# A change to a kernel

A Trainium2 kernel in Tile. Each change is traced through the code before it is run; then its result is given, and at the end why.

## The inputs

From the reference program:

~~~python
D_MODEL = 2048
BATCH = 1
SEQ = 512
DEPTH = 1
PLE_DIM = 256
SG_HEADS = 4
SG_HEAD_DIM = 128
SG_WIDTH = SG_HEADS * SG_HEAD_DIM
SG_CHUNK = 128
SC_GROUPS = 4
SC_GROUP_DIM = 128
SC_WIDTH = SC_GROUPS * SC_GROUP_DIM
SC_KERNEL = 3
GDN_HEADS = 8
GDN_HEAD_DIM = 128
GDN_WIDTH = GDN_HEADS * GDN_HEAD_DIM
GDN_CONV = 4
GDN_CHUNK = 64
MIX_WIDTH = SG_WIDTH + SC_WIDTH + GDN_WIDTH
D_FF = 4 * D_MODEL
EPS = 1e-6
IN_SIZES = (2 * SG_WIDTH, 3 * SC_WIDTH, 3 * GDN_WIDTH, GDN_WIDTH, GDN_HEADS, GDN_HEADS)
IN_COLS = int(sum(IN_SIZES))
IN_SPLITS = [int(s) for s in np.cumsum(IN_SIZES)[:-1]]
kernel_name = "hybrid_sgu_shortconv_gdn_block"
_first_inputs = setup_inputs
_narrow_inputs = setup_inputs
~~~

The reference program's inputs, by name, type and shape:

~~~text
x: float32 [1, 512, 2048]
p: float32 [1, 1, 512, 256]
norm_mix: float32 [1, 2048]
w_in: float32 [1, 2048, 6672]
sg_ln_g: float32 [1, 512]
sg_ln_b: float32 [1, 512]
sg_w: float32 [1, 4, 128, 128]
sg_b: float32 [1, 4, 128]
sc_conv: float32 [1, 3, 512]
gdn_conv: float32 [1, 4, 3072]
gdn_a_log: float32 [1, 8]
gdn_dt_bias: float32 [1, 8]
gdn_norm: float32 [1, 128]
out_norm_a: float32 [1, 512]
out_norm_b: float32 [1, 512]
w_o: float32 [1, 2048, 2048]
norm_ffn: float32 [1, 2048]
w_ff1: float32 [1, 2048, 8192]
w_ff2: float32 [1, 8192, 2048]
norm_ple: float32 [1, 2048]
w_ple_gate: float32 [1, 2048, 2048]
w_ple_proj: float32 [1, 256, 2048]
norm_final: float32 [2048]
~~~

## The kernel

This version passes the check below. Parts that the changes do not touch are left out, as marked.

~~~python
from contextlib import ExitStack
import numpy as np
import concourse.bass as bass
import concourse.tile as tile
from concourse import mybir
from concourse.masks import make_identity
from concourse._compat import with_exitstack
F32 = mybir.dt.float32
F32R = mybir.dt.float32r
BF16 = mybir.dt.bfloat16
U8 = mybir.dt.uint8
AF = mybir.ActivationFunctionType
ALU = mybir.AluOpType
AX = mybir.AxisListType
PSUM = bass.MemoryType.PSUM
P = 128
S = 512
NT = S // P
D = 2048
KD = D // P
DFF = 8192
H = 8
EPS = 1e-6
SG0, SC0, QKV0, Z0, AB0 = 0, 1024, 2560, 5632, 6656
NLEV = 7
WAIT = 16
# ... lines 27 to 35 stand in the diff
    j = np.arange(P)[None, :]
    low = np.zeros((P, P), np.float32)
    for l in range(NLEV):
        b = 1 << l
        low[((i // (2 * b)) == (j // (2 * b))) & ((i & b) != 0) & ((j & b) == 0)] = l + 1
    return low
@with_exitstack
def hybrid_block(ctx: ExitStack, tc: tile.TileContext, x, p, norm_mix, w_in, sg_ln_g, sg_ln_b, sg_w,
                 sg_b, sc_conv, gdn_conv, gdn_a_log, gdn_dt_bias, gdn_norm, out_norm_a, out_norm_b,
                 w_o, norm_ffn, w_ff1, w_ff2, norm_ple, w_ple_gate, w_ple_proj, norm_final,
                 lev_masks, out):
    nc = tc.nc
    x, p = x[0], p[0, 0]
    norm_mix, w_in, sg_ln_g, sg_ln_b, sg_w, sg_b = (a[0] for a in (norm_mix, w_in, sg_ln_g, sg_ln_b, sg_w, sg_b))
    sc_conv, gdn_conv = sc_conv[0], gdn_conv[0]
    w_o, w_ff1, w_ff2, w_ple_gate, w_ple_proj = (a[0] for a in (w_o, w_ff1, w_ff2, w_ple_gate, w_ple_proj))
    out = out[0]
    const = ctx.enter_context(tc.tile_pool(name="const", bufs=1))
# ... lines 54 to 60 stand in the diff
    sgctx = ExitStack()
    uvp = sgctx.enter_context(tc.tile_pool(name="uvp", bufs=1))
    uvg = uvp.tile([P, NT, 1024], F32, name="uvg")
    xctx = ExitStack()
    xp = xctx.enter_context(tc.tile_pool(name="xp", bufs=1))
    xt = [xp.tile([P, D], F32, name=f"x{tt}") for tt in range(NT)]
    gm = xp.tile([P, D], F32, name="gm")
    junk = xp.tile([P, D], BF16, name="junk")
    rh, rl = (r2.tile([P, KD, 256], F32R, name="r2") for _ in range(2))
    first = [(512, 240), (AB0, 16)]
    raw0 = uvg.rearrange("q a (b c) -> q (a b) c", c=256)
    nc.sync.dma_start(gm[:1], norm_mix.unsqueeze(0))
    for tt in range(NT):
        nc.sync.dma_start(xt[tt], x[tt * P:(tt + 1) * P])
        ks = slice(4 * tt, 4 * tt + 4)
        o = 0
        for c0, c in first:
            nc.sync.dma_start(raw0[:, ks, o:o + c],
                              w_in[4 * tt * P:(4 * tt + 4) * P, c0:c0 + c].rearrange("(a q) c -> q a c", q=P))
            o += c
    ident = const.tile([P, P], F32, name="ident")
    make_identity(nc, ident)
# ... lines 83 to 93 left out
    nc.scalar.activation(warm, eps, AF.Square)
# ... lines 95 to 104 left out
    for nm, src in (("gcw", gdn_conv.rearrange("j (g q) -> (j g) q", q=P)),
                    ("scw", sc_conv.rearrange("j (g q) -> (j g) q", q=P)),
                    ("ona", out_norm_a.rearrange("o (g q) -> (o g) q", q=P)),
                    ("onb", out_norm_b.rearrange("o (g q) -> (o g) q", q=P)),
                    ("gno", gdn_norm), ("sgb", sg_b)):
        n = src.shape[0]
        nc.scalar.dma_start(rows[r0:r0 + n], src)
        cols[nm] = (r0, n)
        r0 += n
    nrows = r0
    rows2 = gs.tile([2 * KD, P], F32, name="rows2")
    for i, src in enumerate((norm_ffn, norm_ple)):
        nc.scalar.dma_start(rows2[i * KD:(i + 1) * KD], src.rearrange("o (g q) -> (o g) q", q=P))
    alog = gs.tile([P, H], F32, name="alog")
    nc.scalar.dma_start(alog, gdn_a_log.broadcast_to([P, H]))
    dtb = gs.tile([P, H], F32, name="dtb")
    nc.scalar.dma_start(dtb, gdn_dt_bias.broadcast_to([P, H]))
    def rstd(dst, ssq, n, count):
        ms = small.tile([P, n], F32, name="rs_ms")
        nc.vector.tensor_scalar(ms, ssq, 1.0 / count, EPS, ALU.mult, ALU.add)
        nc.gpsimd.tensor_tensor(dst, ms, mhalf[:, :n], ALU.pow)
    def bc(ap, n):
# ... lines 127 to 152 stand in the diff
        o = 0
        for c0, c in segs:
            parts.append((lambda v, o=o, c=c: v[:, :, o:o + c],
                          wdram[k0 * P:(k0 + kc) * P, c0:c0 + c].rearrange("(a q) c -> q a c", q=P)))
            o += c
        return parts
    ahead = [0]
    bg = []
    def later(gen, wait=PUMP):
        bg.append([gen, wait])
    def step(entry):
        try:
            entry[1] = next(entry[0]) or PUMP
        except StopIteration:
            bg.remove(entry)
    def pump():
        for entry in list(bg):
            step(entry)
    def drain():
        while bg:
            pump()
    def tick():
        for entry in list(bg):
# ... lines 176 to 179 left out
        nc.tensor.matmul(ps, ah, bh, start=start, stop=False)
        nc.tensor.matmul(ps, ah, bl, start=False, stop=False)
        nc.tensor.matmul(ps, al, bh, start=False, stop=stop)
    def split(dh, dl, src, scale=None):
        if scale is None:
            nc.scalar.copy(dh, src)
            nc.vector.tensor_tensor(dl, src, dh.bitcast(F32), ALU.subtract)
        else:
            nc.scalar.activation(dh, src, AF.Copy, scale=scale)
            nc.vector.scalar_tensor_tensor(dl, src, scale, dh.bitcast(F32), ALU.mult, ALU.subtract)
    def transpose_split(pool, tag, src, th, tl, kt, tt):
        ps = pool.tile([P, 4, P], F32, name=tag)
        for q in range(4):
            nc.tensor.transpose(ps[:, q], src[:, q * P:(q + 1) * P], ident)
        split(th[:, kt:kt + 4, tt * P:(tt + 1) * P], tl[:, kt:kt + 4, tt * P:(tt + 1) * P], ps)
    pp = ctx
    pd = pp.enter_context(tc.tile_pool(name="pd", bufs=4, space=PSUM))
    pg = pp.enter_context(tc.tile_pool(name="pg", bufs=4, space=PSUM))
    XH = r1.tile([P, KD, S], F32R, name="XH")
    XL = r1.tile([P, KD, S], F32R, name="XL")
    def mix(k):
        return mixH[k // 8][:, k % 8], mixL[k // 8][:, k % 8]
    def token_major(wdram, segs, xh, xl, nk, psums, kc, order=None):
        n = sum(c for _, c in segs)
        order = order or range(0, nk, kc)
        for i, k0 in enumerate(order):
            wh, wl = wload((kc, n), seg_parts(wdram, segs, k0, kc))
            for a in range(kc):
                k = k0 + a
                for tt in range(NT):
                    ts = slice(tt * P, (tt + 1) * P)
                    mm3(psums[tt][:, :n], xh(k)[:, ts], xl(k)[:, ts], wh[:, a], wl[:, a],
                        i == 0 and a == 0, i == len(order) - 1 and a == kc - 1)
                    tick()
    def feature_major(src, nb, nk, kc, psums):
        for k0 in range(0, nk, kc):
            wh, wl = wload((kc, nb, P), src(k0, kc))
            for a in range(kc):
                k = k0 + a
                for b in range(nb):
                    ps = psums[b]
                    nc.tensor.matmul(ps, wh[:, a, b], XH[:, k], start=k == 0, stop=False)
                    nc.tensor.matmul(ps, wl[:, a, b], XH[:, k], start=False, stop=False)
                    nc.tensor.matmul(ps, wh[:, a, b], XL[:, k], start=False, stop=k == nk - 1)
                    tick()
    def col_blocks(w, cols):
        def src(k0, kc):
            return [(lambda v, b=b: v[:, :, b], w[k0 * P:(k0 + kc) * P, c:c + P].rearrange("(a q) c -> q a c", q=P))
                    for b, c in enumerate(cols)]
        return src
    ab = gs.tile([P, NT, 16], F32, name="ab")
    def gelu(tt, ps, segs):
        o = 0
        for c0, c in segs:
            nc.scalar.activation(uvg[:, tt, c0:c0 + c], ps[:, o:o + c], AF.Gelu_apprx_tanh)
            o += c
    for c in range(4):
        ps = pd.tile([P, 512], F32, name="d")
        nc.tensor.matmul(ps, ones[:1], gm[:1, c * 512:(c + 1) * 512], start=True, stop=True)
        nc.vector.tensor_copy(gm[:, c * 512:(c + 1) * 512], ps)
    for tt in range(NT):
        xv = xt[tt]
        ssq = small.tile([P, 1], F32, name="xssq")
        nc.scalar.activation(junk, xv, AF.Square, accum_out=ssq)
        rs = small.tile([P, 1], F32, name="xrs")
        rstd(rs, ssq, 1, D)
        for k in range(0, KD, 4):
            xs = xv[:, k * P:(k + 4) * P]
            nc.vector.scalar_tensor_tensor(xs, xs, rs, gm[:, k * P:(k + 4) * P], ALU.mult, ALU.mult)
        ks = slice(4 * tt, 4 * tt + 4)
        nc.scalar.copy(rh[:, ks], raw0[:, ks])
        nc.vector.tensor_tensor(rl[:, ks], raw0[:, ks], rh[:, ks].bitcast(F32), ALU.subtract)
        for k in range(0, KD, 4):
            transpose_split(pg, "g", xv[:, k * P:(k + 4) * P], XH, XL, k, tt)
    for tt in range(NT):
        ps = pd.tile([P, 512], F32, name="d")
        ts = slice(tt * P, (tt + 1) * P)
        for k in range(KD):
            mm3(ps[:, :256], XH[:, k, ts], XL[:, k, ts], rh[:, k], rl[:, k], k == 0, k == KD - 1)
# ... lines 259 to 261 left out
    ps = pg.tile([P, P], F32, name="g")
    nc.tensor.transpose(ps[:, :nrows], rows[:nrows], ident[:nrows, :nrows])
    ccol = gs.tile([P, P], F32, name="ccol")
    nc.vector.tensor_copy(ccol[:, :nrows], ps[:, :nrows])
    ps = pg.tile([P, P], F32, name="g")
    nc.tensor.transpose(ps[:, :2 * KD], rows2, ident[:2 * KD, :2 * KD])
    gcol = const.tile([P, 2 * KD], F32, name="gcol")
    nc.vector.tensor_copy(gcol, ps[:, :2 * KD])
    def cslice(nm):
        r0, n = cols[nm]
        return ccol[:, r0:r0 + n]
    ona, onb, gno, sgb = (cslice(nm) for nm in ("ona", "onb", "gno", "sgb"))
# ... lines 274 to 296 left out
    atd = [dram.tile([NT * (P + 1), P], F32, name=f"at{h}") for h in range(H)]
    td = [dram.tile([NT * (P + 1), P], F32, name=f"td{h}") for h in range(H)]
    nb = NT * P // BASE
    betad = dram.tile([S, H], F32, name="betad")
# ... lines 301 to 305 left out
    def prep():
        nc.vector.tensor_tensor(sp, av, mid(dtb, NT), ALU.add)
        nc.scalar.activation(t1, sp, AF.Abs)
        nc.scalar.activation(t1, t1, AF.Exp, scale=-1.0)
        nc.scalar.activation(t2, bv, AF.Exp, scale=-1.0)
        nc.scalar.activation(nea, alog, AF.Exp)
        nc.vector.tensor_scalar(t2, t2, 1.0, None, ALU.add)
# ... lines 313 to 315 left out
        nc.vector.tensor_scalar(t2, t1, 1.0, None, ALU.add)
        nc.scalar.activation(g, t2, AF.Ln)
        nc.vector.tensor_scalar(t2, t2, -1.0, None, ALU.add)
# ... lines 319 to 324 left out
        nc.vector.scalar_tensor_tensor(g, sp, 0.0, g, ALU.max, ALU.add)
        nc.vector.scalar_tensor_tensor(g, g, -1.0, mid(nea, NT), ALU.mult, ALU.mult)
        for _ in range(8):
            yield
        ps = pg.tile([P, 3, NT * H], F32, name="g")
# ... lines 330 to 335 left out
        nc.vector.tensor_tensor(gl, g, gh.bitcast(F32), ALU.subtract)
# ... lines 337 to 341 left out
        for h in range(H + 1):
            if h < H:
                gms[h] = [sg.tile([P, NT, P], F32R, name="gm" + nm, bufs=2) for nm in "hl"]
                for eng, t, v in zip((nc.gpsimd, nc.vector), gms[h], (gh, gl)):
                    eng.tensor_tensor(t, mid(triu, NT), bc(v[:, :, h].bitcast(F32), P), ALU.mult)
            if h:
                ps = pg.tile([P, NT, P], F32, name="g")
                for i, t in enumerate(gms[h - 1]):
# ... lines 350 to 354 left out
            yield
            if h % 2:
                yield
    sg = sgctx.enter_context(tc.tile_pool(name="sg", bufs=1))
    lng = sg.tile([P, 512], F32, name="lng")
    nc.scalar.dma_start(lng, sg_ln_g.unsqueeze(0).broadcast_to([P, 512]))
    lnb = sg.tile([P, 512], F32, name="lnb")
    nc.scalar.dma_start(lnb, sg_ln_b.unsqueeze(0).broadcast_to([P, 512]))
# ... lines 363 to 365 left out
    for h in range(4):
        nc.tensor.transpose(swps[:, h], sw[:, h], ident)
    swT = sg.tile([P, 4, P], F32, name="swT")
    nc.vector.tensor_tensor(swT, swps, mid(triu, 4), ALU.mult)
    mixH = [r2.tile([P, 8, S], F32R, name="r2")]
    mixL = [r2.tile([P, 8, S], F32R, name="r2")]
    vn = sg.tile([P, NT, 512], F32, name="vn")
    def ln():
        for tt in range(NT):
            v = uvg[:, tt, 512:].rearrange("q (h d) -> q h d", h=4)
            mu = sg.tile([P, 4], F32, name="mu", bufs=2)
            nc.vector.tensor_reduce(mu, v, AX.X, ALU.add)
            nc.vector.tensor_scalar(mu, mu, 1.0 / P, None, ALU.mult)
            vc = vn[:, tt].rearrange("q (h d) -> q h d", h=4)
            nc.vector.tensor_tensor(vc, v, bc(mu, P), ALU.subtract)
            sq = sg.tile([P, 4, P], F32, name="sgsq", bufs=2)
            nc.scalar.activation(sq, vc, AF.Square)
            var = sg.tile([P, 4], F32, name="var", bufs=2)
            nc.vector.tensor_reduce(var, sq, AX.X, ALU.add)
            rs = sg.tile([P, 4], F32, name="sgrs", bufs=2)
            rstd(rs, var, 4, P)
            nc.vector.tensor_tensor(vc, vc, bc(rs, P), ALU.mult)
            nc.vector.tensor_tensor(vn[:, tt], vn[:, tt], lng, ALU.mult)
            nc.vector.tensor_tensor(vn[:, tt], vn[:, tt], lnb, ALU.add)
            yield
            yield
            yield
# ... lines 393 to 399 stand in the diff
    drain()
# ... lines 401 to 407 stand in the diff
        yas = {}
        for i in range(4 + 3):
            if i < 4:
                hs = slice(i * P, (i + 1) * P)
                ps = pg.tile([P, NT, P], F32, name="g")
                nc.tensor.matmul(ps, swT[:, i], vn[:, :, hs], start=True, stop=True)
                ya = yas[i] = sg.tile([P, NT, P], F32, name="ya", bufs=4)
                nc.vector.scalar_tensor_tensor(ya, ps, sgb[:, i:i + 1], uvg[:, :, hs], ALU.add, ALU.mult)
                sq = sg.tile([P, 4, P], F32, name="sgsq", bufs=2)
                nc.scalar.activation(sq, ya, AF.Square)
                var = sg.tile([P, 4], F32, name="var", bufs=2)
                nc.vector.tensor_reduce(var, sq, AX.X, ALU.add)
                rs = sg.tile([P, 4], F32, name="sgrs", bufs=2)
                rstd(rs, var, 4, P)
                nc.vector.tensor_tensor(ya, ya, bc(rs, P), ALU.mult)
            if i >= 3:
                ps = pg.tile([P, NT, P], F32, name="g")
                for tt in range(NT):
                    nc.tensor.transpose(ps[:, tt], yas[i - 3][:, tt], ident)
                mh, ml = mix(i - 3)
                split(mh, ml, ps.rearrange("q a b -> q (a b)"), ona[:, i - 3:i - 2])
            yield
    mixd = [dram.tile([P, S], F32, name=f"mix{h}") for h in range(H)]
    gctx = ExitStack()
    if True:
        def conv(dst, src, taps, n, c):
            nc.scalar.activation(dst, src, AF.Copy, scale=taps[:, n - 1, c:c + 1])
            for j in range(1, n):
                nc.vector.scalar_tensor_tensor(dst[:, j:], src[:, :S - j], taps[:, n - 1 - j, c:c + 1], dst[:, j:],
                                               ALU.mult, ALU.add)
        def to_token(src):
            ps = pg.tile([P, NT, P], F32, name="g")
            for n in range(NT):
                nc.tensor.transpose(ps[:, n], src[:, n * P:(n + 1) * P], ident)
# ... lines 442 to 444 left out
        def ssq_of(src, nm, junk=None):
            r = gd.tile([P, NT], F32, name=nm, bufs=2)
            for n in range(NT):
                nc.scalar.activation(src[:, n] if junk is None else junk[:, n], src[:, n], AF.Square,
                                     accum_out=r[:, n:n + 1])
            return r
        def front(c, nm, ps):
            a = gd.tile([P, S], F32, name="f" + nm, bufs=1 if nm == "v" else 2)
            conv(a, ps, gcw, 4, c["h"] + {"q": 0, "k": 8, "v": 16}[nm])
            nc.scalar.activation(a, a, AF.Silu)
            c[nm] = a
        def gate_z(c, ps):
            c["z"] = gd.tile([P, S], F32, name="zs", bufs=2)
            nc.scalar.activation(c["z"], ps, AF.Silu)
        def gdn(c):
# ... lines 460 to 463 left out
            yield Y[0]
# ... lines 465 to 473 left out
            yield Y[1]
# ... lines 475 to 487 left out
            yield Y[2]
# ... lines 489 to 493 left out
            yield Y[3]
# ... lines 495 to 501 left out
            bd = blk[:]
            bd = bass.AP(tensor=bd.tensor, offset=bd.offset, ap=[list(bd.ap[0]), [BASE + 1, BASE]])
            nc.vector.tensor_scalar(rb, bd, EPS, None, ALU.add)
# ... lines 505 to 509 left out
            for j in range(BASE - 1):
                m = BASE - 1 - j
                pr = gd.tile([nb, BASE, BASE], F32, name="tbp", bufs=2)
                nc.gpsimd.tensor_tensor(pr[:, :m, :j + 1], blk[:, j, j + 1:].unsqueeze(2).broadcast_to([nb, m, j + 1]),
                                        tb[:, j, :j + 1].unsqueeze(1).broadcast_to([nb, m, j + 1]), ALU.mult)
                nc.gpsimd.tensor_tensor(tb[:, j + 1:, :j + 1], tb[:, j + 1:, :j + 1], pr[:, :m, :j + 1], ALU.add)
            nc.sync.dma_start(diag(td[h]), tb)
            while "v" not in f:
                yield 1
            yield Y[4]
# ... lines 520 to 522 left out
            yield WAIT
            while h and not done[h - 1]:
                yield 1
# ... lines 526 to 528 left out
            yield Y[5]
            nc.scalar.copy(U, back(T))
            for l in range(BASE.bit_length() - 1, NLEV):
                yield Y[6]
# ... lines 533 to 537 left out
                yield Y[7]
                ps = pg.tile([P, NT, P], F32, name="g")
                if l < NLEV - 1:
# ... lines 541 to 543 left out
                    yield Y[8]
                    nc.scalar.copy(U, back(T))
                else:
                    for n in range(NT):
                        nc.tensor.matmul(ps[:, n], pr[:, n], U[:, n], start=True, stop=True)
                    nc.scalar.copy(U[:P // 2, :, P // 2:], ps[:P // 2, :, P // 2:])
            o = gd.tile([P, NT, P], F32, name="o")
            st = None
            for n in range(NT):
                ks, qs = f["k"][:, n * P:(n + 1) * P], f["q"][:, n * P:(n + 1) * P]
                yield Y[9]
                if n:
                    ps = pg.tile([P, P], F32, name="g")
                    nc.tensor.matmul(ps, ks, st, start=True, stop=True)
                    w = gd.tile([P, P], F32, name="w")
                    nc.vector.scalar_tensor_tensor(w, ps, nber[:, n:n + 1], vb[:, n], ALU.mult, ALU.add)
                else:
                    w = vb[:, 0]
                if n:
                    yield Y[10]
# ... lines 564 to 566 left out
                nc.scalar.copy(vw, ps)
                if n < NT - 1:
                    vt = gd.tile([P, P], F32, name="vt")
                    nc.vector.tensor_scalar(vt, ps, etr[:, n:n + 1], None, ALU.mult)
                    yield Y[11]
# ... lines 572 to 574 left out
                    if n:
                        nc.vector.scalar_tensor_tensor(st2, st, el[:, n:n + 1], ps, ALU.mult, ALU.add)
                    else:
                        nc.vector.tensor_copy(st2, ps)
                if n:
                    ps = pg.tile([P, P], F32, name="g")
                    nc.tensor.matmul(ps, qs, st, start=True, stop=True)
                    nc.scalar.activation(o[:, n], ps, AF.Copy, scale=eg[:, n:n + 1])
                ps = pg.tile([P, P], F32, name="g")
                nc.tensor.matmul(ps, inT[:, n], vw, start=True, stop=True)
                if n:
                    nc.vector.tensor_tensor(o[:, n], o[:, n], ps, ALU.add)
# ... lines 587 to 590 left out
            oss = ssq_of(o, "oss", junk=gd.tile([P, NT, P], F32, name="pr"))
            cc = gd.tile([P, NT], F32, name="cc", bufs=2)
            nc.vector.tensor_tensor(cc, qrs, qrs, ALU.mult)
            nc.vector.tensor_tensor(cc, cc, oss, ALU.mult)
            ors = gd.tile([P, NT], F32, name="ors", bufs=2)
            rstd(ors, cc, NT, P)
            nc.vector.tensor_tensor(ors, ors, qrs, ALU.mult)
            nc.vector.tensor_tensor(o, o, bc(ors, P), ALU.mult)
            yield Y[12]
            ps = back(o)
            zs = f["z"]
            nc.vector.scalar_tensor_tensor(zs, ps.rearrange("q a b -> q (a b)"), gno, zs, ALU.mult, ALU.mult)
            nc.sync.dma_start(mixd[h], zs)
            done[h] = True
        done = [False] * H
        gd = None
        for h in range(H):
            c = {"h": h}
            ps = [pd.tile([P, S], F32, name="d") for _ in range(2)]
# ... lines 610 to 616 stand in the diff
                sct = tc.tile_pool(name="sct", bufs=1, side="right")
                sc = sct.__enter__()
                gd = gctx.enter_context(tc.tile_pool(name="gd", bufs=1))
            while h > 1 and not done[h - 2]:
                pump()
            front(c, "k", ps[0])
# ... lines 623 to 629 stand in the diff
            t = sc.tile([P, S], F32, name="st", bufs=2)
            nc.scalar.copy(t, ps[1])
            nc.vector.tensor_tensor(t, t, ps[2], ALU.mult)
            y = sc.tile([P, S], F32, name="sy")
            conv(y, t, scw, 3, gi)
            nc.vector.tensor_tensor(y, y, ps[0], ALU.mult)
            sq = sc.tile([P, S], F32, name="st", bufs=2)
            nc.scalar.activation(sq, y, AF.Square)
            for _ in range(4):
                yield
            sps = pg.tile([P, S], F32, name="g")
            nc.tensor.matmul(sps, ones, sq, start=True, stop=True)
            rs = sc.tile([P, S], F32, name="st", bufs=2)
            nc.scalar.activation(rs, sps, AF.Sqrt, bias=eps, scale=1.0 / P)
            nc.vector.reciprocal(rs, rs)
            nc.vector.tensor_tensor(y, y, rs, ALU.mult)
            mh, ml = mix(4 + gi)
            split(mh, ml, y, onb[:, gi:gi + 1])
        for gi in range(4):
            ps = [pd.tile([P, S], F32, name="d") for _ in range(3)]
            feature_major(col_blocks(w_in, [SC0 + 512 * i + gi * P for i in range(3)]), 3, KD, 2, ps)
            if gi == 1:
                drain()
                gctx.close()
                r2b = ctx.enter_context(tc.tile_pool(name="r2b", bufs=2))
                res = ctx.enter_context(tc.tile_pool(name="res", bufs=1))
# ... lines 656 to 662 stand in the diff
            next(gen)
            later(gen)
    hs = []
    def load_residual():
        yield from ()
        sct.__exit__(None, None, None)
        gsp.__exit__(None, None, None)
        hp = ctx.enter_context(tc.tile_pool(name="hp", bufs=1))
        for tt in range(NT):
            t = hp.tile([P, D], F32, name=f"h{tt}")
            nc.scalar.dma_start(t, x[tt * P:(tt + 1) * P])
            hs.append(t)
    def chain(*gens):
        for gen in gens:
            yield from gen
    last = bg.pop()
    later(chain(last[0], load_residual()), last[1])
    XH = r1.tile([P, KD, S], F32R, name="XH")
    XL = r1.tile([P, KD, S], F32R, name="XL")
    sets = [0]
    def banks(n=NT):
        pool, nm = ((pd, "d"), (pg, "g"))[sets[0] % 2]
        sets[0] += 1
        return [pool.tile([P, 512], F32, name=nm) for _ in range(n)], pool, nm
    def accumulate(tt, c, ps, scale=None):
        hc = hs[tt][:, c * 512:(c + 1) * 512]
        if scale is None:
            nc.vector.tensor_tensor(hc, hc, ps, ALU.add)
        else:
# ... lines 692 to 698 stand in the diff
        ps = pool.tile([P, S], F32, name=nm)
        for tt in range(NT):
# ... lines 701 to 721 stand in the diff
            nc.scalar.activation(ps[tt], hc, AF.Square, accum_out=ss[:, tt, c:c + 1])
        def rest():
            for j in (2 * c, 2 * c + 1):
                if g0 == 0 and j in FAST:
                    fast_tiles(j, pool, nm)
                    yield
                    yield
                else:
                    for k in (2 * j, 2 * j + 1):
                        plain_tile(k, pool, nm, g0)
                        yield
        later(rest())
    def rcols(ss, nm):
        s1 = res.tile([P, NT], F32, name=nm + "s")
        nc.vector.tensor_reduce(s1, ss, AX.X, ALU.add)
        r = res.tile([P, NT], F32, name=nm)
        rstd(r, s1, NT, D)
        return r
    ss = res.tile([P, NT, 4], F32, name="ss1")
    extra = {}
    for part in (1, 0):
# ... lines 743 to 749 stand in the diff
                for tt in range(NT):
# ... lines 751 to 770 stand in the diff
            for tt in range(NT):
                nc.tensor.transpose(ps[:, tt], ptok[:, tt], ident)
            split(pH[:, k], pL[:, k], ps.rearrange("q a b -> q (a b)"))
            yield
    ss2 = res.tile([P, NT, 4], F32, name="ss2")
    def pair_combos(v):
        b = v.rearrange("q (a b) -> q a b", b=P)
# ... lines 778 to 813 stand in the diff
                k = 2 * j + a
                for b, dst in ((0, ba), (1, bd)):
                    for h0, h1 in ((0, HS), (HS, S)) if i == 0 and a == 0 and b else ((0, S),):
                        nc.tensor.matmul(dst.rearrange("q a b -> q (a b)")[:, h0:h1], wh[:, a, b], XH[:, k, h0:h1],
                                         start=False, stop=False)
                    nc.tensor.matmul(dst, wl[:, a, b], XH[:, k], start=False, stop=False)
# ... lines 820 to 834 stand in the diff
              for t, o in ((hb[0], 0), (hb[0], 8), (hb[1], 0))]
    def up():
        for g in range(2 * NCH):
            yield from up_group(g, *((pg, "g") if g == 1 else (pd, "d")))
    def down(ch, c):
        ps, pool, nm = banks() if ch == NCH - 1 else ([pg.tile([P, 512], F32, name="g") for _ in range(NT)], pg, "g")
        for half in range(2):
            hh, hl = hidden[(2 * ch + half) % 3]
            k0 = 4 * ch + 2 * half
            wh, wl = wload((2, 512), seg_parts(w_ff2, [(c * 512, 512)], k0, 2))
            for a in range(2):
                for tt in range(NT):
                    ts = slice(tt * P, (tt + 1) * P)
                    mm3(ps[tt], hh[:, a, ts], hl[:, a, ts], wh[:, a], wl[:, a], not half and a == 0, half == 1 and a == 1)
                    tick()
            if half and ch < NCH - 1:
                for tt in range(NT):
                    accumulate(tt, c, ps[tt], rf)
# ... lines 853 to 869 stand in the diff
        for _ in down(NCH - 1, c):
            pass
        if c == 1:
            pk = r2b.tile([P, 8, S], F32R, name="r2")
            pH, pL = pk[:, 0:2], pk[:, 2:4]
            entry = bg.pop()
            later(chain(entry[0], load_p(pd, "d")), entry[1])
    rp = res.tile([P, NT], F32, name="rp")
    def scale_cols():
        s1 = res.tile([P, NT], F32, name="rps")
        nc.vector.tensor_reduce(s1, ss2, AX.X, ALU.add)
        rstd(rp, s1, NT, D)
        yield
    later(scale_cols())
    ss = res.tile([P, NT, 5], F32, name="ss3")
# ... lines 885 to 891 stand in the diff
        pj = pjs[:, (c0 // 512) % 2, tt, c0 % 512:c0 % 512 + n]
        hc = hs[tt][:, c0:c0 + n]
        nc.scalar.activation(ps[:, :n], ps[:, :n], AF.Sigmoid, scale=rp[:, tt:tt + 1])
        nc.vector.tensor_tensor(pj, pj, ps[:, :n], ALU.mult)
        nc.vector.tensor_tensor(hc, hc, pj, ALU.add)
        nc.scalar.activation(ps[:, :n], hc, AF.Square, accum_out=ss[:, tt, i:i + 1])
        nc.vector.tensor_tensor(hc, hc, gr[:, c0 % 512:c0 % 512 + n], ALU.mult)
    xh, xl = lambda k: XH[:, k], lambda k: XL[:, k]
    ple(0)
    ple(1)
    for c0, n, i in ((0, 512, 0), (512, 512, 1), (1024, 512, 2), (1536, 256, 3)):
        if i in (1, 2):
# ... lines 904 to 917 stand in the diff
        for k in range(KD):
            mm3(ps[tt][:, :256], xh(k)[:, ts], xl(k)[:, ts], rh[:, k], rl[:, k], k == 0, k == KD - 1)
        finish(tt, 1792, 256, 4, ps[tt], gr)
        s1 = small.tile([P, 1], F32, name="fs")
        nc.vector.tensor_reduce(s1, ss[:, tt], AX.X, ALU.add)
        rr = small.tile([P, 1], F32, name="fr")
        rstd(rr, s1, 1, D)
        ht = hs[tt]
        nc.scalar.activation(ht[:, :768], ht[:, :768], AF.Copy, scale=rr)
        nc.sync.dma_start(out[tt * P:(tt + 1) * P, :768], ht[:, :768])
        nc.vector.tensor_scalar(ht[:, 768:], ht[:, 768:], rr, None, ALU.mult)
        nc.scalar.dma_start(out[tt * P:(tt + 1) * P, 768:], ht[:, 768:])
_INS = ['x', 'p', 'norm_mix', 'w_in', 'sg_ln_g', 'sg_ln_b', 'sg_w', 'sg_b', 'sc_conv', 'gdn_conv',
        'gdn_a_log', 'gdn_dt_bias', 'gdn_norm', 'out_norm_a', 'out_norm_b', 'w_o', 'norm_ffn', 'w_ff1',
        'w_ff2', 'norm_ple', 'w_ple_gate', 'w_ple_proj', 'norm_final']
_OUTS = [((1, 512, 2048), 'float32')]
def kernel(**inputs):
    import concourse.bacc as bacc
    from concourse.bass_utils import run_bass_kernel_spmd
# ... lines 937 to 939 left out
    for name, a in named:
        arrays[f"in_{name}_dram"] = a
        args.append(nc.dram_tensor(f"in_{name}_dram", a.shape, mybir.dt.from_np(a.dtype), kind="ExternalInput").ap())
    for i, (shape, dtype) in enumerate(_OUTS):
        args.append(nc.dram_tensor(f"out_{i}_dram", shape, mybir.dt.from_np(np.dtype(dtype)), kind="ExternalOutput").ap())
# ... lines 945 to 948 left out
~~~

## The check

Each version is built for the chip and then run in the instruction-level simulator with its race detector on. The run must end, and the outputs must be finite and agree with the reference within bounds. A version can fail by a data race, a semaphore race, a deadlock, NaN or inf, wrong values, a read of memory that it has not written, or a refusal by the build. The simulator fills memory that was never written with NaN and refuses most reads of bytes that still belong to an earlier tile. Tile gives a tile its slot at its first write; tiles of one tag take their slots in the order in which the code first writes them, while other ready work may be reordered; a deadlock over slots is found when the kernel is built.

## Change 1, to the kernel above

~~~diff
--- before.py
+++ after.py
@@ -27,9 +27,16 @@
 Y = (13, 1, 3, 3, 9, 6, 4, 3, 3, 1, 3, 4, 12)
 BASE = 16
 PUMP = 3
+GLOW = (0,)
+ILOW = (1, 3, 5, 7)
+RING = 2816
+KC1 = 1
+KC2 = 2
+KC3 = 1
 HS = S // 2
-FAST = (0, 1, 2, 3, 4, 6)
-PLAIN = (5, 7)
+FAST = (0, 1, 2, 3, 4, 5, 6, 7)
+PLAIN = ()
+NXR = 8
 AHEAD1 = 200
 def block_levels():
     i = np.arange(P)[:, None]
@@ -54,7 +61,9 @@
     dram = ctx.enter_context(tc.tile_pool(name="dram", bufs=1, space=bass.MemoryType.DRAM))
     r1 = ctx.enter_context(tc.tile_pool(name="r1", bufs=1))
     r2 = ctx.enter_context(tc.tile_pool(name="r2", bufs=2))
-    wst = ctx.enter_context(tc.tile_pool(name="wst", bufs=3))
+    wst = ctx.enter_context(tc.tile_pool(name="wst", bufs=1))
+    ring = [wst.tile([P, RING], dt, name=nm) for nm, dt in (("wraw", F32), ("wh", F32R), ("wl", F32R))]
+    spot = [0]
     small = ctx.enter_context(tc.tile_pool(name="small", bufs=2))
     gsp = tc.tile_pool(name="gs", bufs=1, side="right")
     gs = gsp.__enter__()
@@ -127,26 +136,30 @@
         return ap.unsqueeze(2).broadcast_to([ap.shape[0], ap.shape[1], n])
     def mid(ap, n):
         return ap.unsqueeze(1).broadcast_to([ap.shape[0], n, ap.shape[1]])
-    def wload(shape, parts, dst=None, combine=None):
+    def place(n):
+        at = spot[0] if spot[0] + n <= RING else 0
+        spot[0] = at + n
+        return at
+    def wload(shape, parts, dst=None, combine=None, low=nc.vector):
         n = int(np.prod(shape))
+        at = place(n)
         def view(t):
-            t = t[:, :n]
+            t = t[:, at:at + n]
             if len(shape) == 1:
                 return t
             if len(shape) == 2:
                 return t.rearrange("q (a b) -> q a b", a=shape[0])
             return t.rearrange("q (a b c) -> q a b c", a=shape[0], b=shape[1])
-        raw = wst.tile([P, 1024], F32, name="wraw")
+        rv = view(ring[0])
         if dst is None:
-            dst = view(wst.tile([P, 1024], F32R, name="wh")), view(wst.tile([P, 1024], F32R, name="wl"))
-        rv = view(raw)
+            dst = view(ring[1]), view(ring[2])
         with tc.high_priority(offset=ahead[0]):
             for sel, src in parts:
                 nc.sync.dma_start(sel(rv), src)
             if combine:
                 combine(rv)
             nc.scalar.copy(dst[0], rv)
-            nc.vector.tensor_tensor(dst[1], rv, dst[0].bitcast(F32), ALU.subtract)
+            low.tensor_tensor(dst[1], rv, dst[0].bitcast(F32), ALU.subtract)
         return dst
     def seg_parts(wdram, segs, k0, kc):
         parts = []
@@ -393,7 +406,7 @@
     later(prep())
     ps = [pd.tile([P, 512], F32, name="d") for _ in range(NT)]
     segs = [(752, 272), (0, 120)]
-    token_major(w_in, segs, lambda k: XH[:, k], lambda k: XL[:, k], KD, ps, 2)
+    token_major(w_in, segs, lambda k: XH[:, k], lambda k: XL[:, k], KD, ps, KC1)
     for tt in range(NT):
         gelu(tt, ps[tt], segs)
     ahead[0] = 2000
@@ -401,7 +414,7 @@
     later(ln())
     ps = [pg.tile([P, 512], F32, name="g") for _ in range(NT)]
     segs = [(120, 392)]
-    token_major(w_in, segs, lambda k: XH[:, k], lambda k: XL[:, k], KD, ps, 2)
+    token_major(w_in, segs, lambda k: XH[:, k], lambda k: XL[:, k], KD, ps, KC1)
     for tt in range(NT):
         gelu(tt, ps[tt], segs)
     def sgu():
@@ -610,7 +623,7 @@
             if h == 0:
                 drain()
                 later(sgu())
-            feature_major(col_blocks(w_in, [QKV0 + 1024 + h * P, QKV0 + h * P]), 2, KD, 4, ps)
+            feature_major(col_blocks(w_in, [QKV0 + 1024 + h * P, QKV0 + h * P]), 2, KD, KC2, ps)
             if h == 0:
                 drain()
                 sgctx.close()
@@ -623,7 +636,7 @@
             front(c, "q", ps[1])
             later(gdn(c))
             ps = [pd.tile([P, S], F32, name="d") for _ in range(2)]
-            feature_major(col_blocks(w_in, [QKV0 + 2048 + h * P, Z0 + h * P]), 2, KD, 4, ps)
+            feature_major(col_blocks(w_in, [QKV0 + 2048 + h * P, Z0 + h * P]), 2, KD, KC2, ps)
             front(c, "v", ps[0])
             gate_z(c, ps[1])
         def short_conv(gi, ps):
@@ -656,7 +669,9 @@
                 mixH.append(r2b.tile([P, 8, S], F32R, name="r2"))
                 mixL.append(r2b.tile([P, 8, S], F32R, name="r2"))
                 for h in range(H):
-                    mt = res.tile([P, S], F32, name="xa" if h % 2 else "xs")
+                    if h % 2 == 0:
+                        mt2 = res.tile([P, 4, HS], F32, name="xs").rearrange("q (t a) b -> q t (a b)", t=2)
+                    mt = mt2[:, h % 2]
                     nc.sync.dma_start(mt, mixd[h])
                     split(*mix(8 + h), mt)
             gen = short_conv(gi, ps)
@@ -692,7 +707,7 @@
             nc.vector.scalar_tensor_tensor(hc, ps, scale[:, tt:tt + 1], hc, ALU.mult, ALU.add)
         return hc
     def grow(src, c):
-        t = res.tile([P, 512], F32, name="xs")
+        t = res.tile([P, 4, HS], F32, name="xs")[:, :2].rearrange("q a b -> q (a b)")
         nc.scalar.dma_start(t, src[:, c * 512:(c + 1) * 512].broadcast_to([P, 512]))
         return t
     def plain_tile(k, pool, nm, g0):
@@ -701,21 +716,37 @@
             nc.tensor.transpose(ps[:, tt * P:(tt + 1) * P], hs[tt][:, k * P:(k + 1) * P], ident)
         split(XH[:, k], XL[:, k], ps, gcol[:, g0 + k:g0 + k + 1])
     def fast_tiles(j, pool, nm):
-        xa = res.tile([P, 2, 2, HS], F32, name="xa")
-        for i in range(2):
-            k = 2 * j + i
-            ps = pool.tile([P, S], F32, name=nm)
+        ps = []
+        for k in (2 * j, 2 * j + 1):
+            t = pool.tile([P, S], F32, name=nm)
             for tt in range(NT):
-                nc.tensor.transpose(ps[:, tt * P:(tt + 1) * P], hs[tt][:, k * P:(k + 1) * P], ident)
-            nc.scalar.activation(xa[:, i], ps.rearrange("q (a b) -> q a b", a=2), AF.Copy, scale=gcol[:, k:k + 1])
-        xs = res.tile([P, 3, HS], F32, name="xs")
-        nc.vector.tensor_tensor(xs[:, 0], xa[:, 0, 1], xa[:, 1, 1], ALU.add)
-        nc.vector.tensor_tensor(xs[:, 1], xs[:, 0], xa[:, 0, 0], ALU.subtract)
-        nc.vector.tensor_tensor(xs[:, 2], xa[:, 1, 0], xs[:, 1], ALU.subtract)
-        nc.vector.tensor_tensor(xa[:, 0, 1], xa[:, 0, 0], xa[:, 0, 1], ALU.subtract)
-        ks = slice(2 * j, 2 * j + 2)
-        split(XH[:, ks], XL[:, ks], xa.rearrange("q a b c -> q a (b c)"))
-        split(*extra[j], xs)
+                nc.tensor.transpose(t[:, tt * P:(tt + 1) * P], hs[tt][:, k * P:(k + 1) * P], ident)
+            ps.append(t)
+        g = [gcol[:, k:k + 1] for k in (2 * j, 2 * j + 1)]
+        xs = res.tile([P, 4, HS], F32, name="xs")
+        lo, hi = slice(0, HS), slice(HS, S)
+        def fma(dst, i, half, other, op):
+            nc.vector.scalar_tensor_tensor(dst, ps[i][:, half], g[i], other, ALU.mult, op)
+        nc.scalar.activation(xs[:, 3], ps[0][:, hi], AF.Copy, scale=g[0])
+        fma(xs[:, 0], 1, hi, xs[:, 3], ALU.add)
+        fma(xs[:, 1], 0, lo, xs[:, 0], ALU.subtract)
+        fma(xs[:, 2], 1, lo, xs[:, 1], ALU.add)
+        fma(xs[:, 3], 0, lo, xs[:, 3], ALU.subtract)
+        k = 2 * j
+        split(XH[:, k, lo], XL[:, k, lo], ps[0][:, lo], g[0])
+        split(XH[:, k + 1], XL[:, k + 1], ps[1], g[1])
+        split(XH[:, k, hi], XL[:, k, hi], xs[:, 3])
+        for parts, low in zip(extra[j], (False, True)):
+            o = 0
+            for i, t in enumerate(parts):
+                n = t.shape[1]
+                if low:
+                    hi_ = high[i] if len(high) == len(parts) else high[0][:, o:o + n]
+                    nc.vector.tensor_tensor(t, xs[:, o:o + n], hi_.bitcast(F32), ALU.subtract)
+                else:
+                    nc.scalar.copy(t, xs[:, o:o + n])
+                o += n
+            high = parts
     def residual(c, ps, pool, nm, ss, g0, scale=None):
         for tt in range(NT):
             hc = accumulate(tt, c, ps[tt], scale)
@@ -743,7 +774,7 @@
         for c in range(4):
             ps, pool, nm = banks()
             token_major(w_o[part * 1024:(part + 1) * 1024], [(c * 512, 512)], lambda k: mix(8 * part + k)[0],
-                        lambda k: mix(8 * part + k)[1], 8, ps, 2)
+                        lambda k: mix(8 * part + k)[1], 8, ps, KC3)
             if part and c == 0:
                 drain()
             if part:
@@ -751,20 +782,28 @@
                     accumulate(tt, c, ps[tt])
                 if c == 3:
                     xb = [r2b.tile([P, 16, HS], F32R, name="r2") for _ in range(2)]
-                    for i in range(4):
-                        o = 6 * (i % 2)
-                        extra[FAST[i]] = xb[i // 2][:, o:o + 3], xb[i // 2][:, o + 3:o + 6]
-                    extra[FAST[4]] = xb[0][:, 12:15], xb[1][:, 12:15]
+                    xr = res.tile([P, NXR, HS], F32R, name="xr")
+                    three = [t[:, i:i + 3] for t in xb for i in range(0, 15, 3)] + [xr[:, i:i + 3] for i in range(0, NXR - 2, 3)]
+                    one = [xb[0][:, 15:], xb[1][:, 15:]] + [xr[:, i:i + 1] for i in range(NXR // 3 * 3, NXR)]
+                    for j in FAST[:5]:
+                        extra[j] = [three.pop(0)], [three.pop(0)]
+                    if len(three) > 1:
+                        extra[FAST[5]] = [three.pop(0)], [three.pop(0)]
+                    else:
+                        extra[FAST[5]] = [three.pop(0)], [one.pop(0) for _ in range(3)]
             else:
                 if c == 3:
                     hb = [r2.tile([P, 16, HS], F32R, name="r2") for _ in range(2)]
-                    extra[FAST[5]] = hb[1][:, 8:11], hb[1][:, 11:14]
+                    extra[FAST[6]] = [hb[1][:, 8:11]], [hb[1][:, 11:14]]
+                    one += [hb[1][:, 14:15], hb[1][:, 15:]]
+                    for j in FAST[7:]:
+                        extra[j] = [one.pop(0) for _ in range(3)], [one.pop(0) for _ in range(3)]
                 residual(c, ps, pool, nm, ss, 0)
     rf = rcols(ss, "rf")
     nc.vector.tensor_tensor(rf, rf, rf, ALU.mult)
     def load_p(pool, nm):
         for k in range(2):
-            ptok = res.tile([P, NT, P], F32, name="xa")
+            ptok = res.tile([P, 4, HS], F32, name="xs")[:, :2].rearrange("q a (b c) -> q (a b) c", b=2)
             nc.scalar.dma_start(ptok, p.rearrange("(a q) c -> q a c", q=P)[:, :, k * P:(k + 1) * P])
             yield 5
             ps = pool.tile([P, NT, P], F32, name=nm)
@@ -778,36 +817,50 @@
         nc.vector.tensor_tensor(b[:, 4:6], b[:, 0:4:3], b[:, 1:2].broadcast_to([P, 2, P]), ALU.subtract)
         nc.vector.tensor_tensor(b[:, 1], b[:, 3], b[:, 4], ALU.add)
         nc.vector.tensor_tensor(b[:, 6], b[:, 2], b[:, 1], ALU.subtract)
+    def pairs(e):
+        return tuple(z[:, 0] for z in e)
     def up_group(g, pool, nm):
         ba, bb, bc_, bd = (pool.tile([P, 2, HS], F32, name=nm) for _ in range(4))
         def src(j):
             return w_ff1[2 * j * P:(2 * j + 2) * P, g * 256:(g + 1) * 256].rearrange("(a q) c -> q a c", q=P)
         for i, j in enumerate(FAST):
             wh, wl = wload((7 * P,), [(lambda v: v[:, :4 * P].rearrange("q (a c) -> q a c", a=2), src(j))],
-                           combine=pair_combos)
+                           combine=pair_combos, low=nc.gpsimd if g in GLOW and i in ILOW else nc.vector)
             k = 2 * j
-            eh, el_ = extra[j]
-            xs = [(XH[:, k, :HS], XL[:, k, :HS]), (XH[:, k + 1, :HS], XL[:, k + 1, :HS]), (eh[:, 2], el_[:, 2]),
-                  (XH[:, k + 1, HS:], XL[:, k + 1, HS:]), (eh[:, 0], el_[:, 0]), (eh[:, 1], el_[:, 1]),
-                  (XH[:, k, HS:], XL[:, k, HS:])]
+            e = list(zip(*(z if len(z) > 1 else [z[0][:, q:q + 1] for q in range(3)] for z in extra[j])))
+            xs = [(XH[:, k, :HS], XL[:, k, :HS]), (XH[:, k + 1, :HS], XL[:, k + 1, :HS]), pairs(e[2]),
+                  (XH[:, k + 1, HS:], XL[:, k + 1, HS:]), pairs(e[0]), pairs(e[1]), (XH[:, k, HS:], XL[:, k, HS:])]
             for m, (slot, dst, half) in enumerate(((0, bc_, 0), (2, ba, 0), (3, bd, 0), (6, ba, 1), (4, bc_, 1),
                                                    (1, bb, 0), (5, bb, 1))):
                 ws = slice(slot * P, (slot + 1) * P)
                 xh, xl = xs[m]
-                stop = i == len(FAST) - 1 and m in (4, 6)
+                stop = i == len(FAST) - 1 and m in ((4, 6) if PLAIN else (2, 3, 4, 6))
                 ps = dst[:, half]
                 nc.tensor.matmul(ps, wh[:, ws], xh, start=i == 0 and m in (0, 1, 2, 5), stop=False)
                 nc.tensor.matmul(ps, wl[:, ws], xh, start=False, stop=False)
                 nc.tensor.matmul(ps, wh[:, ws], xl, start=False, stop=stop)
                 if m % 2:
                     tick()
+            if PLAIN or i < len(FAST) - 1:
+                yield
+        s = res.tile([P, 4, HS], F32, name="xs")
+        nc.scalar.copy(s[:, 0], bc_[:, 0])
+        nc.vector.tensor_tensor(s[:, 1], s[:, 0], bb[:, 0], ALU.subtract)
+        nc.vector.tensor_tensor(s[:, 2], s[:, 1], bb[:, 1], ALU.add)
+        sa, v = s[:, 0:4:2], s[:, 1:4:2]
+        nc.vector.tensor_tensor(v, s[:, 1:3], bc_[:, 1:2].broadcast_to([P, 2, HS]), ALU.subtract)
+        def finish():
+            nc.vector.tensor_tensor(sa, sa, ba, ALU.add)
+            nc.vector.tensor_tensor(v, v, bd, ALU.add)
+            hh, hl = hidden[g % 3]
+            for o, t in ((0, sa), (1, v)):
+                nc.scalar.activation(t, t, AF.Relu)
+                nc.scalar.activation(t, t, AF.Square)
+                dh, dl = (z[:, o].rearrange("q (a b) -> q a b", a=2) for z in (hh, hl))
+                split(dh, dl, t)
+        if not PLAIN:
+            finish()
             yield
-        s = res.tile([P, 3, HS], F32, name="xs")
-        v = res.tile([P, 2, HS], F32, name="xa")
-        nc.scalar.copy(s[:, 0], bc_[:, 0])
-        nc.vector.tensor_tensor(s[:, 1], s[:, 0], bb[:, 0], ALU.add)
-        nc.vector.tensor_tensor(s[:, 2], s[:, 1], bb[:, 1], ALU.add)
-        nc.vector.tensor_tensor(v, s[:, 1:], bc_[:, 1:2].broadcast_to([P, 2, HS]), ALU.subtract)
         for i, j in enumerate(PLAIN):
             wh, wl = wload((2, 2, P), [(lambda v: v.rearrange("q a b c -> q a (b c)"), src(j))])
             for a in range(2):
@@ -820,15 +873,7 @@
                     nc.tensor.matmul(dst, wh[:, a, b], XL[:, k], start=False, stop=i == len(PLAIN) - 1 and a == 1)
                     tick()
             if i == len(PLAIN) - 1:
-                sa = s[:, 0:3:2]
-                nc.vector.tensor_tensor(sa, sa, ba, ALU.add)
-                nc.vector.tensor_tensor(v, v, bd, ALU.add)
-                hh, hl = hidden[g % 3]
-                for o, t in ((0, sa), (1, v)):
-                    nc.scalar.activation(t, t, AF.Relu)
-                    nc.scalar.activation(t, t, AF.Square)
-                    dh, dl = (z[:, o].rearrange("q (a b) -> q a b", a=2) for z in (hh, hl))
-                    split(dh, dl, t)
+                finish()
             yield
     NCH = DFF // 512
     hidden = [(t[:, o:o + 4].rearrange("q (a b) c -> q a (b c)", a=2), t[:, o + 4:o + 8].rearrange("q (a b) c -> q a (b c)", a=2))
@@ -853,17 +898,22 @@
             yield
         if ch == NCH - 1:
             residual(c, ps, pool, nm, ss2, KD, rf)
+    spot[0] = 0
     u = up()
     for _ in range(16):
         next(u)
     drain()
     for ch in range(NCH - 1):
         for c in range(4):
-            for _ in down(ch, c):
+            if ch == 0 and c == 0:
                 next(u)
+            for i, _ in enumerate(down(ch, c)):
                 next(u)
+                if ch or c < 3 or i == 0:
+                    next(u)
     for _ in u:
         pass
+    sets[0] += 1
     XH = r1.tile([P, KD, S], F32R, name="XH")
     XL = r1.tile([P, KD, S], F32R, name="XL")
     for c in range(4):
@@ -885,7 +935,7 @@
     pjs = r2b.tile([P, 2, NT, 512], F32, name="r2")
     def ple(c):
         ps, pool, nm = banks()
-        token_major(w_ple_proj, [(c * 512, 512)], lambda k: pH[:, k], lambda k: pL[:, k], 2, ps, 2)
+        token_major(w_ple_proj, [(c * 512, 512)], lambda k: pH[:, k], lambda k: pL[:, k], 2, ps, KC3)
         for tt in range(NT):
             nc.scalar.copy(pjs[:, c % 2, tt], ps[tt])
     def finish(tt, c0, n, i, ps, gr):
@@ -904,14 +954,15 @@
             ple(i + 1)
         gr = grow(norm_final.unsqueeze(0), c0 // 512)
         ps, pool, nm = banks()
-        token_major(w_ple_gate, [(c0, n)], xh, xl, KD, ps, 2 if n == 512 else 4)
+        token_major(w_ple_gate, [(c0, n)], xh, xl, KD, ps, KC3 if n == 512 else 2 * KC3)
         for tt in range(NT):
             finish(tt, c0, n, i, ps[tt], gr)
     drain()
     rh = r2.tile([P, KD, 256], F32R, name="r2")
     rl = r2b.tile([P, KD, 256], F32R, name="r2")
-    for k0 in range(0, KD, 4):
-        wload((4, 256), seg_parts(w_ple_gate, [(1792, 256)], k0, 4), dst=(rh[:, k0:k0 + 4], rl[:, k0:k0 + 4]))
+    for k0 in range(0, KD, 2 * KC3):
+        ks = slice(k0, k0 + 2 * KC3)
+        wload((2 * KC3, 256), seg_parts(w_ple_gate, [(1792, 256)], k0, 2 * KC3), dst=(rh[:, ks], rl[:, ks]))
     ps, pool, nm = banks()
     for tt in range(NT):
         ts = slice(tt * P, (tt + 1) * P)
~~~

### Trace

1. Hunks in order.
- Constants: `GLOW`, `ILOW`, `RING = 2816`, `KC1..KC3 = 1, 2, 1`, `FAST` = all eight pairs, `PLAIN = ()`, `NXR = 8`.
- `wst`: `bufs=1`, three persistent tiles `ring` of 2816 columns.
- `wload`: takes columns of `ring` through `place`; the low-part engine is a parameter.
- Two `token_major` calls: kc 2 to 1.
- Two `feature_major` calls: kc 4 to 2.
- `mixd` reload: two heads share one `xs` tile of `[P, 4, HS]`.
- `grow`: half of an `xs` tile.
- `fast_tiles`: two PSUM tiles live, new combinations, piecewise `extra`.
- `w_o`: kc 1.
- `extra`: slots taken from `xb`, new `xr`, `hb[1]`.
- `load_p`: `ptok` from tag `xs`.
- `up_group`: eight pairs, GpSimd low part, new `stop`, new `s`, `finish`.
- The PLAIN tail calls `finish`.
- Driver: `spot[0] = 0`, new `next(u)` counts, `sets[0] += 1`.
- PLE: smaller kc.

2. Ring. The largest request is 896 (`7 * P`); others are 392, 512, 768 (`(2, 3, P)`) and 1024 in `down`. `place` wraps to 0 when `spot + n > RING`, so every view is in bounds. Each `wload` is consumed by matmuls written before the same caller's next `wload`. `up_group` and `down` yield only after those matmuls. Reuse of columns is therefore a write-after-read on one tile, which Tile orders. `high_priority` moves only ready work.

3. SBUF. `wst` goes from 3×3×4096 = 36864 to 3×11264 = 33792 bytes per partition. `res` loses `xa` (4096), `xs` grows from 3072 to 4096, and `xr` adds 8192. The net is −3072 −4096 +1024 +8192 = +2048. The other pools are partly left out, so the total cannot be formed. This remains an open risk of refusal.

4. `extra` slots. `three` holds 5 + 5 from `xb`, plus `xr[0:3]` and `xr[3:6]` from `range(0, 6, 3)`: 12 in all. `FAST[:5]` pops 10 and `FAST[5]` pops the last two. `one` = `xb[0][15]`, `xb[1][15]`, `xr[6]`, `xr[7]`, then `hb[1][14]`, `hb[1][15]`: exactly the six that `FAST[7]` pops. `hidden` uses `hb[0]` and `hb[1][0:8]`, and `FAST[6]` uses `hb[1][8:14]`, so nothing overlaps. `extra[6]` and `extra[7]` are set at `c == 3` before `residual` creates the generator that needs them.

5. Copy loop. On the first pass `low` is False and `high` is not read; it is then bound to the high parts. On the second pass the lengths agree (1 and 1, or 3 and 3), so `high[i]` pairs with `xs[:, o:o + n]`. Shapes `[P, 3, HS]` or `[P, 1, HS]` match. In `up_group`, `e[q]` is a (hi, lo) pair of `[P, 1, HS]`, and `pairs` drops the unit axis.

6. Operands. Write A = `ps[0]·g0`, B = `ps[1]·g1`, with halves 1 (lo) and 2 (hi). `fma` computes `ps·g op other`, with one PSUM tensor input.
- xs3 = A2, xs0 = B2 + A2 (as before).
- xs1' = A1 − xs0, the negative of the old `xs[:, 1] = xs0 − A1`.
- xs2 = B1 + xs1' = B1 − old xs1, unchanged.
- xs3 = A1 − A2 goes to `XH[:, k, hi]`, as before.
`XH[:, k, lo]` = A1 and `XH[:, k + 1]` = B. Is the sign of xs1 compensated? `e[1]` feeds m = 5, `bb[:, 0]`, and `s[:, 1] = s[:, 0] − bb[:, 0]` replaces the old add. The signs cancel.

7. Combination. s2 = s1 + bb1. `v = s[:, 1:4:2]` receives `s[:, 1:3] − bc1`: slot 1 is overwritten in place from slot 1, and slot 3 is written from slot 2. Slot 2 is only read, so no input is clobbered before use. `sa = s[:, 0:4:2]` is slots 0 and 2, as the old `0:3:2`. Values equal the passing formula.

8. PSUM bits. `start` falls on the first matmul in each bank at i = 0: m = 0 `bc_`, 1 `ba`, 2 `bd`, 5 `bb`. The second halves m = 3, 4, 6 find cleared bits and overwrite, the idiom the Trainium skill's page "PSUM — Partial Sum Buffer" gives for two groups in one bank with disjoint columns.

9. Who writes `bd[:, 1]`? The tuple list has `(3, bd, 0)` as the only `bd` entry: destinations are bc0, ba0, bd0, ba1, bc1, bb0, bb1. In the passing code `bd[:, 1]` was written by the PLAIN loop. Its line `for h0, h1 in ((0, HS), (HS, S)) if i == 0 and a == 0 and b` splits the first `bd` matmul so that the unwritten upper half is overwritten while the lower half accumulates. With `PLAIN = ()` that loop has no trips. `finish` still runs `nc.vector.tensor_tensor(v, v, bd, ALU.add)` over the full `[P, 2, HS]` tile. Columns 256 to 511 of `bd` are never written under this tile's name. The seven-product scheme needs an addend on only one half of `v`, but the code adds both halves.

10. What those bytes hold. At g = 0, `bd` is a fresh tile of tag `d` in `pd`. Its bank earlier held `w_o` accumulators and transposes of other tiles. The `start` at m = 2 clears bits and leaves the data. The bytes still belong to an earlier tile, so the simulator refuses the read. This happens on every schedule, at the first `finish`.

11. GpSimd low part, g = 0, odd i. All three operands are SBUF ring views, so the PSUM ban does not apply. The output dtype is float32r; the printed GpSimd write into the F32R `gm` tiles is the same form, and the Trainium skill does not say more.

12. Driver counts. Each group yields 8 times (7 in the loop, 1 after `finish`): 32×8 = 256. Calls: 16 first, +1 at ch = 0, c = 0, then 15×4×2×2 = 240, −1 at ch = 0, c = 3, i = 1, total 256. The 256th `next` is the last yield, so no `StopIteration` arises. For ch ≥ 1, group 2ch+2 finishes at c = 1's end and writes `hidden[(2ch+2) % 3]`, which `down(ch)` does not read. Group 2ch+3 finishes on the last `next`, after c = 3's matmuls. At ch = 0 group 2 ends at call 24 and group 3 at call 32, the last. Ordering holds.

13. Slots. `xs` has one slot; `mt2`, `fast_tiles`, `s` and `grow` each finish their readers in code order. `ptok` is live across `yield 5`, but `load_p` is chained behind `rest`, which with `g0 = KD` uses only `plain_tile`. `fast_tiles` takes two of four banks, released by the `Square` reads already written. The first 16 calls tick leftover `rest` work: pool set count 8 gives c = 3 on `pg`, while g = 0 holds `pd`. Group 0 issues 3 ticks per pair; whether `fast_tiles(7)` is written before i = 7 depends on the `tick` lines that are left out. A miss would also be an unwritten read. `sets[0] += 1` starts the last `down` on `pg`, away from group 31's `pd` banks.

14. Weighing. The read of `bd[:, 1]` in `finish` is certain and follows from printed lines. A build refusal for 2048 extra bytes would come earlier but cannot be shown; a slot deadlock was not found. Forecast: the build succeeds and the simulator stops at `tensor_tensor(v, v, bd, ALU.add)` in group 0, on PSUM bytes that still belong to an earlier tile.

Verdict before the run: it reads memory that it has not written, or goes out of bounds (chance of passing: 4 in 100).

### Result

The version read memory that it had not written, or went out of bounds.

~~~text
RuntimeError: Attempt to read data for psum tensor d_7850 (id: 404) accessed memory that's potentially conflicting with
  - d_7726 (line 721, id: 400)
~~~

## Trying a fix

Steps 9 and 10 found this. d_7850 (id 404) is read as `bd`; d_7726 (id 400, line 721) is the `t` of `fast_tiles`, whose bytes remain in the upper half. `finish` must add `bd` only where products wrote it, with both halves kept for a nonempty `PLAIN`.

~~~diff
--- before.py
+++ after.py
@@ -852,5 +852,6 @@
         def finish():
             nc.vector.tensor_tensor(sa, sa, ba, ALU.add)
-            nc.vector.tensor_tensor(v, v, bd, ALU.add)
+            nv = 2 if PLAIN else 1
+            nc.vector.tensor_tensor(v[:, :nv], v[:, :nv], bd[:, :nv], ALU.add)
             hh, hl = hidden[g % 3]
             for o, t in ((0, sa), (1, v)):
~~~

With `PLAIN` empty, the add reads only `bd[:, 0]`, written by slot 3 in all eight pairs. The upper half of `v`, s2 minus bc1, already expands to W01·A2 + W11·B2, so it needs no addend. No tile, slot or yield count changes. The remaining risk is a later fault that the early stop hid, in the driver or ring reuse; the recounted order and algebra make that small. Chance of passing: 88 in 100.

The patched version passed the check.

The run confirms that the build and the simulator accept the patched version and that its outputs agree with the reference; it was not run on a chip. The patch cures the fault: it drops a read that no product feeds and adds no order. It gives up no part of the change, and the GpSimd low part stays. The branch `nv = 2` was not exercised, since `PLAIN` is empty. No printed line shows another place to mend.

## Why change 1 failed

The rule comes from the check: for most reads, the bytes that an instruction reads must have been written under the name of the tile it reads. Before the change, the `PLAIN` loop protected the full-width add, because its matmuls covered both halves of `bd` before the last trip reached it.

A chip would be harmed (not run): the Trainium skill's page "PSUM — Partial Sum Buffer" states that `first_mm` clears bits and leaves unwritten bytes with their old data, so stale values would be added into `v[:, 1]` with no error.

The trace in hindsight. Steps 9 and 10 decided it. Step 2 contradicts itself: "The largest request is 896", yet it lists 1024 for `down`, whose `(2, 512)` is the larger, still within 2816. Its sentence that each `wload` is consumed by matmuls before the same caller's next one is false for the last `wload` loop, which fills `rh` and `rl`: no matmul stands between its trips. There the scalar copy and the vector subtract are the readers of the ring columns, and Tile orders their reuse as well, so the conclusion stands. The other counts hold on recount: +2048 bytes, 12 and 6 slots, 256 calls. Step 3's space doubt is settled, since the build succeeded. Step 13 rested on left-out `tick` lines; the patched version keeps that driver code and ran clean in the simulator. Step 11 leaned on a similar printed GpSimd write; the patched version keeps that path too, and its outputs agreed with the reference. Step 13 also misnames an access: `nc.scalar.activation(ps[tt], hc, AF.Square, ...)` writes `ps[tt]` and reads `hc`, so the banks are released after `Square` writes, not reads; its conclusion is unaffected. No second fault showed.

To carry over. When a constant empties a loop of matmuls, list for each PSUM tile the column ranges that the remaining matmuls write, and compare them with the range that the evacuating instruction reads.
